# A change to a kernel

A Trainium2 kernel in raw Bass. Each change is traced through the code before it is run; then its result is given, and at the end why.

## The inputs

From the reference program:

~~~python
D_MODEL = 1024
BATCH = 1
SEQ = 512
DEPTH = 2
N_MEM = 256
D_MIX = D_MODEL
D_RWKV = D_MIX // 2
RW_HEAD = 64
RW_HEADS = D_RWKV // RW_HEAD
RW_W_RANK = 64
RW_A_RANK = 64
RW_G_RANK = 128
RW_V_RANK = 32
RW_SPLITS = [D_RWKV, 2 * D_RWKV, 3 * D_RWKV, 3 * D_RWKV + RW_W_RANK, 3 * D_RWKV + RW_W_RANK + RW_A_RANK]
RW_COLS = 3 * D_RWKV + RW_W_RANK + RW_A_RANK + RW_G_RANK
D_S5 = D_MIX - D_RWKV
S5_CH = 16
S5_GROUPS = D_S5 // S5_CH
S5_STATE = 64
D_IN = RW_COLS + D_S5
XA_HEADS = 4
XA_HEAD = D_MODEL // XA_HEADS
PEER_HEADS = 8
PEER_NKEYS = 128
PEER_N = PEER_NKEYS * PEER_NKEYS
PEER_DQ = 256
PEER_DHALF = PEER_DQ // 2
PEER_TOPK = 16
PEER_BLOCK = 128
RMS_EPS = 1e-6
GN_EPS = 64e-5
kernel_name = 'hybrid_rwkv7_s5_peer_memxattn'
~~~

The reference program's inputs, by name, type and shape:

~~~text
x: float32 [1, 512, 1024]
mem: float32 [1, 256, 1024]
norm_mix: float32 [2, 1024]
w_in: float32 [2, 1024, 2304]
rw_mu: float32 [2, 1792]
rw_w0: float32 [2, 512]
rw_w2: float32 [2, 64, 512]
rw_a0: float32 [2, 512]
rw_a2: float32 [2, 64, 512]
rw_g2: float32 [2, 128, 512]
rw_kk: float32 [2, 512]
rw_ka: float32 [2, 512]
rw_rk: float32 [2, 8, 64]
rw_v0: float32 [1, 512]
rw_v1: float32 [1, 1024, 32]
rw_v2: float32 [1, 32, 512]
rw_lnx_g: float32 [2, 512]
rw_lnx_b: float32 [2, 512]
s5_a_re: float32 [2, 32, 64]
s5_a_im: float32 [2, 32, 64]
s5_log_dt: float32 [2, 32]
s5_b_re: float32 [2, 32, 64, 16]
s5_b_im: float32 [2, 32, 64, 16]
s5_c_re: float32 [2, 32, 16, 64]
s5_c_im: float32 [2, 32, 16, 64]
s5_d: float32 [2, 512]
s5_glu_w: float32 [2, 512, 512]
s5_glu_b: float32 [2, 512]
s5_out_g: float32 [2, 512]
w_out: float32 [2, 1024, 1024]
norm_xa: float32 [2, 1024]
norm_mem: float32 [2, 1024]
xa_wq: float32 [2, 1024, 1024]
xa_wk: float32 [2, 1024, 1024]
xa_wv: float32 [2, 1024, 1024]
xa_wo: float32 [2, 1024, 1024]
norm_ffn: float32 [2, 1024]
peer_wq: float32 [2, 1024, 2048]
peer_keys: float32 [2, 8, 2, 128, 128]
peer_u: float32 [2, 16384, 1024]
peer_v: float32 [2, 16384, 1024]
norm_final: float32 [1024]
~~~

## The kernel

This version passes the check below. Parts that the changes do not touch are left out, as marked.

~~~python
import math
from contextlib import ExitStack
import concourse.bass as bass
from concourse import mybir
F32 = mybir.dt.float32
BF16 = mybir.dt.bfloat16
F32R = mybir.dt.float32r
ALU = mybir.AluOpType
ACT = mybir.ActivationFunctionType
AX = mybir.AxisListType
P = 128
D = 1024
KD = D // P
T = 512
DEPTH = 2
N_MEM = 256
D_HALF = 512
KH = D_HALF // P
RW_TILES = 14
IN_TILES = 18
HEADS, HEAD = 8, 64
CH = 64
NCH = T // CH
TB = T // P
S5_PAIRS = 16
S5_C = 16
SC = 8
SN = T // SC
XA_HEADS, XA_HEAD = 4, 256
PH, NKEY, TOPK = 8, 128, 16
HALF_KEYS = NKEY // 2
RMS_EPS, GN_EPS = 1e-6, 64e-5
# ... lines 33 to 47 left out
        self.sem, self.base, self.n = sem, 0, 0
    def at(self, n):
        return self.base + n
# ... lines 51 to 54 left out
        self.nc, self.ctx, self.dram, self.known = nc, ctx, dram, {}
        self.c, self.made = {}, 0
        self.xT = self.vec = self.vectors = None
# ... lines 58 to 73 left out
    def link(ins):
        s.n += 1
        ins.then_inc(s.sem, 1)
        engine.wait_ge(s.sem, s.n)
# ... lines 78 to 91 left out
        link(pool.affine_select(out=wide[:, k, :], in_=hm, compare_op=ALU.is_gt if strict else ALU.is_ge,
                                fill=0.0, base=0, pattern=[[1, P]], channel_multiplier=-1))
        both(c["gram_mask"][:, k, :], wide[:, k, :])
    link(pool.affine_select(out=wide[:, 0, :], in_=hm, compare_op=ALU.is_gt, fill=0.0, base=0,
                            pattern=[[-1, P]], channel_multiplier=1))
# ... lines 97 to 104 left out
        link(pool.affine_select(out=o[:, :, 1, :], in_=o[:, :, 1, :], compare_op=ALU.is_ge, fill=0.0,
                                base=0, pattern=[[-2 * b, P // (2 * b)], [0, b]], channel_multiplier=1))
        link(pool.affine_select(out=o[:, :, 1, :], in_=o[:, :, 1, :], compare_op=ALU.is_gt, fill=0.0,
                                base=b, pattern=[[2 * b, P // (2 * b)], [0, b]], channel_multiplier=-1))
# ... lines 109 to 113 left out
    link(pool.affine_select(out=ev, in_=ev, compare_op=ALU.not_equal, fill=1.0, base=-1,
                            pattern=[[-2, P // 2], [0, 1]], channel_multiplier=1))
# ... lines 116 to 118 left out
    squared, summed, meaned, rooted = (pg.counts(f"norm_{n}") for n in ("squared", "summed", "meaned", "rooted"))
# ... lines 120 to 124 left out
        root, rstd = (ctx.enter_context(pg.sbuf(n, [P, T], F32)) for n in ("final_root", "final_rstd"))
        ps = [ctx.enter_context(pg.psum(f"final_ps{b}", [P, T // 2], F32)) for b in range(2)]
        halves = [slice(h * T // 2, (h + 1) * T // 2) for h in range(2)]
# ... lines 128 to 179 left out
    at = VEC[name] + k
# ... lines 181 to 192 left out
        self.high, self.low = (pg.placed(f"{name}_x_{n}", [P, KD, T], F32R, at) for n, at in (("high", high), ("low", low)))
# ... lines 194 to 198 left out
def vec(pg, name):
    n = {"mu": RW_TILES}.get(name, KD if name.startswith("norm") else KH)
    return pg.vec[:, VEC[name]:VEC[name] + n]
def mixer(pg, layer):
    nc, dram = pg.nc, pg.dram
    def buf(own, name, shape):
        return own.enter_context(pg.sbuf(name, shape, F32))
    with ExitStack() as whole:
        mixT = buf(whole, "mixT", [P, KD, T])
        with ExitStack() as rw:
# ... lines 209 to 212 left out
            with ExitStack() as inner:
# ... lines 214 to 219 left out
                e_in = [m[n][:, :, :].rearrange("p t n -> p (t n)").rearrange("p (g a n) -> p g a n", g=4, a=2)
                        for n in ("kk", "lw", "cum", "v")]
                taps = m["ar"][:, :, :, :, :].rearrange("p t b a n -> p (t b a n)").rearrange("p (t k n) -> p t k n", t=4, n=P)
                u_by_step = m["rk"][:, 1].rearrange("p t n -> p (t n)").rearrange("p (t g n) -> p t g n", t=KH, g=4)
# ... lines 224 to 226 left out
                s_sum = buf(inner, "s5_sum", [P, 4, 4, 2, SN])
            rounded = {n: rw.enter_context(pg.sbuf(f"{n}_rounded", sh, F32R)) for n, sh in shared.items()}
            buf(rw, "states_kept", [P, 2, NCH, KH, HEAD])
            rounded["sum"] = rw.enter_context(pg.sbuf("sum_rounded", [P, KH, T], F32R))
            st["both"] = states
# ... lines 232 to 238 stand in the diff
    lw, cum, e, av, kk = (m[n] for n in ("lw", "cum", "e", "av", "kk"))
    rT, kT, gate, uT = rk[:, 0], rk[:, 1], mixT[:, 0:KH, :], mixT[:, KH:KD, :]
    p_end = m["p_end"]
    squared, summed, meaned, rooted = (pg.counts(f"norm_{n}") for n in ("squared", "summed", "meaned", "rooted"))
# ... lines 243 to 248 left out
    small_loaded, squashed, cleared = pg.counts("lora_loaded"), pg.counts("lora_squashed"), pg.counts("cleared")
    low, low_taken = pg.counts("lora_summed"), pg.counts("lora_taken")
    v1_summed, v1_taken, v2_summed, v2_taken = (pg.counts(n) for n in ("v1_summed", "v1_taken", "v2_summed", "v2_taken"))
    first_loaded, first_stored = pg.counts("v_first_loaded"), pg.counts("v_first_stored")
    kk_made, kk_squared, kk_summed, kk_rooted = (pg.counts(n) for n in ("kk_made", "heads_squared", "heads_summed", "heads_rooted"))
    kk_turned, kk_widened, kk_spread, kk_scaled = pg.counts("turned"), pg.counts("heads_widened"), pg.counts("spread"), pg.counts("kk_scaled")
# ... lines 255 to 257 left out
             [wag[:, i, :] for i in range(2)]
# ... lines 259 to 265 stand in the diff
        buf("in_x_room", [P, KD, T])
        raw = [buf(f"in_w{b}", [P, D]) for b in range(IN_RAW)]
        wh, wl = ([buf(f"in_w_{n}{b}", [P, D], F32R) for b in range(IN_SPLIT)] for n in ("high", "low"))
        raw_of = lambda j: first["raw"][j] if j < 2 else raw[j % IN_RAW]
# ... lines 270 to 285 stand in the diff
            def load(j):
# ... lines 287 to 291 left out
            sp.dma_start(wa[0:64], dram["w2"][layer]).then_inc(small_loaded.sem, 16)
            sp.dma_start(wa[64:128], dram["a2"][layer]).then_inc(small_loaded.sem, 16)
# ... lines 294 to 300 stand in the diff
                    sp.dma_start(dram["xa_k"][1][:, k0:k1, :], pg.k_out[:, k0:k1, :]).then_inc(k_stored.sem, 16)
                for l in range(DEPTH):
                    own = slice(l * S5_PAIRS, (l + 1) * S5_PAIRS)
# ... lines 304 to 310 left out
            if layer == 0:
# ... lines 312 to 314 left out
                sp.wait_ge(k_stored.sem, k_stored.at(16 * len(K_PARTS)))
# ... lines 316 to 321 stand in the diff
        @block.tensor
        def _(pe):
            def tile(j):
# ... lines 325 to 327 left out
                for n, k in enumerate(PLANE_ORDER):
# ... lines 329 to 333 left out
                    w = slice(k * P, (k + 1) * P)
# ... lines 335 to 352 stand in the diff
                    pe.wait_ge(small_loaded.sem, small_loaded.at(16 * small))
                if j in LORA_AFTER:
# ... lines 355 to 377 stand in the diff
                    pe.wait_ge(v1_taken.sem, v1_taken.at(1))
                    for t in (0, 1) if j == 11 else (2, 3):
                        if t >= 2:
                            pe.wait_ge(v2_taken.sem, v2_taken.at(t - 1))
                        pe.matmul(ps[(4, 7)[t % 2]][:, :], v2[:, t * P:(t + 1) * P], vl[:, :], start=True, stop=True) \
# ... lines 383 to 390 left out
        def _(act):
            def high(j):
# ... lines 393 to 395 left out
                    act.wait_ge(loaded[j % IN_RAW].sem, loaded[j % IN_RAW].at(16 * ((j - 2) // IN_RAW + 1)))
# ... lines 397 to 415 stand in the diff
                scaled_high(act, pg, ahead, "norm_mix", PLANE_ORDER[n], layer).then_inc(x_high_made.sem, 1)
            for n in range(ready["squares"], KD):
# ... lines 418 to 421 left out
            act.activation(root, rstd, ACT.Sqrt).then_inc(rooted.sem, 1)
            for j in range(IN_TILES):
                if j + IN_SPLIT < IN_TILES:
                    high(j + IN_SPLIT)
                if j == 2:
                    act.wait_ge(shifted.sem, shifted.at(2))
                    act.activation(wag[:, 1, :], wag[:, 1, :], ACT.Sigmoid)
                    act.activation(wag[0:64, 0, :], wag[0:64, 0, :], ACT.Tanh).then_inc(squashed.sem, 1)
                if j in LORA_AFTER:
                    take_lora(j - 3, LORA_AFTER[j])
                if j in (5, 6):
                    for t in (2 * (j - 5), 2 * (j - 5) + 1):
                        act.wait_ge(kk_made.sem, kk_made.at(t + 1))
                        act.activation(kk_sq[:, t, :], kk[:, t, :], ACT.Square).then_inc(kk_squared.sem, 1)
                if j == 7:
                    act.wait_ge(logs_made.sem, logs_made.at(1))
                    act.activation(lw[:, :, :], lw[:, :, :], ACT.Exp, scale=DECAY_SCALE).then_inc(exps_made.sem, 1)
# ... lines 439 to 449 stand in the diff
                    act.wait_ge(b_made.sem, b_made.at(1))
                    for t in (0, 1) if j == 12 else (2, 3):
                        act.wait_ge(v2_summed.sem, v2_summed.at(t + 1))
                        act.activation(av[:, t, :], ps[(4, 7)[t % 2]][:, :], ACT.Sigmoid, bias=vec(pg, "v0")[:, t:t + 1]) \
                            .then_inc(v2_taken.sem, 1)
        @block.vector
        def _(dve):
# ... lines 457 to 508 left out
            dve.tensor_scalar(rstd, ps[7][:, :], 1.0 / D, RMS_EPS, ALU.mult, ALU.add).then_inc(meaned.sem, 1)
            if layer:
                dve.wait_ge(small_loaded.sem, small_loaded.at(16 * small))
                dve.tensor_tensor(v1[:, :, :], v1[:, :, :], gain.rearrange("p (k a) -> p k a", a=1).to_broadcast([P, KD, 32]), ALU.mult) \
                    .then_inc(v1_scaled.sem, 1)
            dve.wait_ge(rooted.sem, rooted.at(1))
            link(dve.reciprocal(rstd, root))
            dve.wait_ge(cleared.sem, cleared.at(1))
            for j in range(IN_TILES):
# ... lines 518 to 522 left out
                if 2 <= j < 6:
                    t = j - 2
# ... lines 525 to 531 stand in the diff
                        last = dve.tensor_tensor_scan(cum[:, t, :], pg.c["chunk_keep"][:, :], lw[:, t, :], 0.0, ALU.mult, ALU.add)
# ... lines 533 to 539 stand in the diff
                    dve.wait_ge(low_taken.sem, low_taken.at(12))
                    for t in range(KH):
                        last = dve.tensor_scalar(ka[:, t, :], av[:, t, :], -1.0, vec(pg, "ka")[:, t:t + 1], ALU.add, ALU.mult)
                    link(last)
# ... lines 544 to 551 stand in the diff
                    receive((2, 3))
                if j == 10:
                    for t in range(KH):
                        dve.wait_ge(kk_spread.sem, kk_spread.at(t + 1))
                        last = dve.tensor_tensor(kk[:, t, :], kk[:, t, :], wide[t][:, :], ALU.mult)
# ... lines 557 to 586 left out
                if j == 16:
                    dve.wait_ge(rk_summed.sem, rk_summed.at(1))
                    for t in range(KH):
                        last = dve.tensor_tensor(e[:, t, :], wide[t][:, :], v[:, t, :], ALU.mult)
                    link(last)
    for s, n in ((squared, KD), (summed, 1), (meaned, 1), (rooted, 1), (v1_scaled, 1 if layer else 0), (x_high_made, KD), (x_low_made, KD),
                 (squares_added, KD - 1), (first_raw_loaded[0], 16), (first_raw_loaded[1], 16),
                 (high_made, IN_TILES), (low_made, IN_TILES), (in_summed, IN_TILES), (in_taken, IN_TILES), (shifted, RW_TILES),
                 (small_loaded, 16 * small), (squashed, 1), (cleared, 1), (low, 12), (low_taken, 12), (kk_made, KH), (kk_squared, KH),
                 (kk_summed, 1), (kk_rooted, 1), (kk_turned, 1), (kk_widened, 1), (kk_spread, KH), (kk_scaled, 1), (logs_made, 1), (exps_made, 3),
                 (rk_made, 1), (rk_summed, 1), (heads_scaled, 1), (b_made, 1)):
        s.passed(n)
    for s, n in ((v1_summed, 1), (v1_taken, 1), (v2_summed, KH), (v2_taken, KH), (first_loaded, 16)) if layer else \
# ... lines 600 to 618 left out
def rwkv_chunks(pg, layer, r, st, ps, e_in, first_taps, uT, u_by_step):
# ... lines 620 to 624 left out
    taps_loaded = pg.counts("s5_taps_loaded")
    with ExitStack() as ctx:
        def buf(name, shape):
            return [ctx.enter_context(pg.sbuf(f"{name}{s}", shape, F32)) for s in range(SEATS)]
        tok = buf("tok", [P, 2, 5, P])
        gram = buf("gram", [P, 4, 4, CH])
        low, inner = (buf(n, [P, 4, CH]) for n in ("low", "inner"))
# ... lines 632 to 634 left out
        halves = [(h, slice(64 * h, 64 * h + 64)) for h in range(2)]
# ... lines 636 to 803 left out
                        dve.tensor_tensor(st["rq"][:, p, tb * P:(tb + 1) * P].rearrange("p (c n) -> p c n", c=2), ends[:, :, q, 1, :],
                                          r["ar"][:, p, tb, 1, :].rearrange("p (c n) -> p c n", c=2), ALU.add)
# ... lines 806 to 852 left out
HALF_TILES = [("glu", i) for i in range(4)] + [("first", i) for i in range(7)] + [("second", i) for i in range(7)] + \
# ... lines 854 to 856 left out
MAP_PIECES = [(part, k0) for part in (1, 0) for k0 in (0, SC // 2)]
def mixer_tail(pg, layer, m, st, banks, e_in, u_by_step, s_sum, taps, rounded, mixT):
    nc, dram = pg.nc, pg.dram
    y, rq, hh, bonus = st["y"], st["rq"], st["hh"], m["e"]
# ... lines 861 to 867 left out
    squared, var_summed, varied, rooted = (pg.counts(n) for n in ("heads_squared", "heads_summed", "gn_varied", "heads_rooted"))
    turned, widened, spread, spread_taken = (pg.counts(n) for n in ("turned", "heads_widened", "spread", "gn_spread_taken"))
    in_loaded = [pg.counts(f"s5_in_loaded{t}") for t in range(4)]
    s_in, s_taken = pg.counts("s5_in_summed"), pg.counts("s5_in_taken")
    turns_loaded, taps_loaded = pg.counts("s5_loaded"), pg.counts("s5_taps_loaded")
    map_loaded, map_made = [pg.counts(f"s5_map_loaded{b}") for b in range(2)], pg.counts("s5_map_made")
    x_made, y_in, skipped, cleared = (pg.counts(n) for n in ("s5_states_made", "s5_y_summed", "s5_skipped", "cleared"))
# ... lines 875 to 884 left out
    with ExitStack() as ctx:
        def buf(name, shape, dt=F32):
# ... lines 887 to 898 stand in the diff
        both = rounded["ar"][:, :, :, :, :].rearrange("p t b a n -> p (t b a n)").rearrange("p (a t n) -> p a t n", a=2, n=T)
# ... lines 900 to 913 stand in the diff
        @block.sync
        def _(sp):
            def load(j):
                kind, i = HALF_TILES[j]
# ... lines 918 to 922 left out
            sp.wait_ge(taps_loaded.sem, taps_loaded.at(16))
            sp.dma_start(taps[:, 2:4], dram["s5_taps"][layer][:, 2:4]).then_inc(taps_loaded.sem, 16)
            sp.dma_start(taps[:, 0], dram["s5_taps"][layer][:, 0]).then_inc(taps_loaded.sem, 16)
            sp.dma_start(turns[:, :, :, :], dram["s5_turns"][layer]).then_inc(turns_loaded.sem, 16)
            for n in range(len(MAP_PIECES)):
                part, k0 = MAP_PIECES[n]
                if n >= 2:
                    sp.wait_ge(map_made.sem, map_made.at(n - 1))
                sp.dma_start(packed[n % 2][:, :, :, :], dram["s5_g"][layer][:, part, k0:k0 + SC // 2]).then_inc(map_loaded[n % 2].sem, 16)
# ... lines 932 to 934 left out
            for j in range(NHALF, len(HALF_TILES)):
                load(j)
                if j == 13:
                    sp.wait_ge(out_summed.sem, out_summed.at(1))
# ... lines 939 to 944 stand in the diff
            def taps_of(some):
                for j in some:
                    t, k = j // SC, j % SC
                    pe.matmul(yps[t][:, k:SC, :], taps[:, t, k, :], u8[:, t, 0:SC - k, :],
                              start=(k == 0), stop=False, skip_group_check=True)
            def half_tile(j, k0=0, k1=KH):
                kind, i = HALF_TILES[j]
# ... lines 952 to 965 left out
            halves = [(h, slice(64 * h, 64 * h + 64)) for h in range(2)]
            def s5_in(some):
                for j in some:
                    t, g, part = j // 8, j // 2 % 4, j % 2
                    if g == part == 0:
# ... lines 971 to 978 stand in the diff
                if n >= 2:
                    pe.wait_ge(stepped.sem, stepped.at(n - 1))
                for p in range(KH):
                    for h, hs in halves:
                        last = pe.matmul(step_ps[hs, p, :], st["f"][hs, n, p, :], hh[hs, n - 1, p, :], start=True, stop=True)
# ... lines 984 to 987 left out
            pe.wait_ge(taps_loaded.sem, taps_loaded.at(48))
            taps_of(range(2 * SC, 3 * SC))
            for t in range(KH):
                pe.wait_ge(s_taken.sem, s_taken.at(t + 1))
                for n in range(1, NCH):
                    for h, hs in halves:
                        last = pe.matmul(at_front[t][hs, n * CH:(n + 1) * CH], hh[hs, n - 1, t, :],
                                         rq[hs, t, n * CH:(n + 1) * CH], start=True, stop=True)
                last.then_inc(y_summed.sem, 1)
            taps_of(range(3 * SC, 3 * SC + 4))
            for t in range(KH):
                pe.wait_ge(y_added.sem, y_added.at(t + 1))
# ... lines 1000 to 1013 stand in the diff
                        q, rows = 4 * t + g, slice(32 * g, 32 * g + 32)
                        last = pe.matmul(yps[t][rows, k, :], out_map[part][:, k, q, :], x[:, part, q, 0:SN],
# ... lines 1016 to 1029 stand in the diff
            s5_out(3, 0)
            pe.wait_ge(x_made.sem, x_made.at(2))
            for t in range(KH):
                s5_out(t, 1).then_inc(y_in.sem, 1)
# ... lines 1034 to 1040 left out
            for j in range(4, 8):
                pe.wait_ge(skipped.sem, skipped.at(j - 3))
# ... lines 1043 to 1052 left out
        def _(act):
# ... lines 1054 to 1067 left out
            def widen(n):
                part, k0 = MAP_PIECES[n]
                act.wait_ge(map_loaded[n % 2].sem, map_loaded[n % 2].at(16 * (n // 2 + 1)))
                for h in range(2):
                    last = act.activation(out_map[part][:, k0:k0 + SC // 2, :, 16 * h:16 * h + 16], packed[n % 2][:, :, :, :], ACT.Copy,
                                          scale=pg.c["head_ones"][:, HEAD * h:HEAD * h + 1])
                last.then_inc(map_made.sem, 1)
            widen(0)
            widen(1)
            act.wait_ge(s_in.sem, s_in.at(1))
            for g in range(4):
                act.activation(s_sum[:, :, g].rearrange("p t a n -> p t (a n)"), in_ps[g][:, :].rearrange("p (t n) -> p t n", n=P),
                               ACT.Copy).then_inc(s_taken.sem, 1)
# ... lines 1081 to 1085 left out
            for t in range(KH):
# ... lines 1087 to 1097 stand in the diff
                act.wait_ge(glu_high.sem, glu_high.at(2 * t + 1))
                split_high(act, rhs["glu"][0][:, t, :], yT[:, t, :]).then_inc(glu_high.sem, 1)
            for i in range(KH):
# ... lines 1101 to 1104 left out
                act.activation(glu[:, i, :], place["glu"][i][:, :], ACT.Sigmoid, bias=vec(pg, "glu_b")[:, i:i + 1]).then_inc(gated.sem, 1)
# ... lines 1106 to 1124 left out
        def _(dve):
# ... lines 1126 to 1133 left out
            def turn(j):
                q = slice(8 * (j % 2), 8 * (j % 2) + 8)
                pairs = s_sum[:, :, :, :, :].rearrange("p t g a n -> p (t g) a n")[:, q]
                out, part, by = ((tmp[:, 0], 0, rotr), (tmp[:, 1], 1, roti), (sc[:, 0], 0, roti), (sc[:, 1], 1, rotr))[j // 2]
# ... lines 1138 to 1145 left out
            for t in range(KH):
                dve.wait_ge(y_summed.sem, y_summed.at(t + 1))
                dve.tensor_tensor(y[:, t, CH:T], y[:, t, CH:T], at_front[t][:, CH:T], ALU.add).then_inc(y_added.sem, 1)
# ... lines 1149 to 1159 left out
            scan = lambda part: dve.tensor_tensor_scan(pairs(sc[:, part]), pairs(keep), pairs(rot[:, part]), 0.0, ALU.mult, ALU.add)
            scan(0)
# ... lines 1162 to 1171 stand in the diff
            dve.tensor_tensor(x[:, 1, :, 1:SN + 1], rot[:, 0], rot[:, 1], ALU.add).then_inc(x_made.sem, 1)
            for t in range(KH):
                dve.wait_ge(spread.sem, spread.at(t + 1))
                last = dve.scalar_tensor_tensor(out=y[:, t, :], in0=y[:, t, :], scalar=vec(pg, "lnx_g")[:, t:t + 1],
# ... lines 1176 to 1179 left out
            for t in range(KH):
                dve.wait_ge(y_in.sem, y_in.at(t + 1))
                dve.scalar_tensor_tensor(out=yT[:, t, :], in0=uT[:, t, :], scalar=vec(pg, "s5_d")[:, t:t + 1], in1=ps[4 + t][:, :],
                                         op0=ALU.mult, op1=ALU.add).then_inc(skipped.sem, 1)
# ... lines 1184 to 1244 left out
            take(seconds[7])
            dve.wait_ge(taken.sem, taken.at(KD))
    for s, n in ((moved, NCH - 2), (stepped, NCH - 2), (y_summed, KH), (y_added, KH), (mean_summed, KH), (centred, KH), (squared, KH),
                 (var_summed, 1), (varied, 1), (rooted, 1), (turned, 1), (widened, 1), (spread, KH), (spread_taken, KH),
                 (turns_loaded, 16), (taps_loaded, 48), (map_loaded[0], 32), (map_loaded[1], 32), (map_made, len(MAP_PIECES)), (x_made, 2), (y_in, KH), (skipped, KH), (cleared, 1),
                 (high_made, len(HALF_TILES)), (low_made, len(HALF_TILES)), (summed, len(HALF_TILES)), (taken, KD),
                 (glu_high, 2 * KH), (glu_low, KH), (mix_made, KD), (mix_high, KD), (mix_low, KD), (gated, KH), (multiplied, KH), (gated_added, KH - 1),
                 (s_in, 1), (s_taken, 4), *((in_loaded[t], IN_LOADS[t]) for t in range(4)), (out_squared, KH), (out_summed, 1), (out_meaned, 1), (out_rooted, 1)):
        s.passed(n)
    for j in range(len(HALF_TILES)):
        loaded[j % NHALF].passed(16)
SMALL = 24
RING = 4
KGROUPS = {"b": ((0, 4), (4, 8)), "c": ((0, 3), (3, 6), (6, 9))}
PROLOGUE_TILES = [(x, l, i) for x, l in (("k", 0), ("v", 0), ("v", 1), ("k", 1)) for i in range(KD)]
# ... lines 1260 to 1263 left out
def prologue(pg):
    nc, c, dram = pg.nc, pg.c, pg.dram
    LQ = DEPTH * S5_PAIRS
    basics_made, made, cleared, taps_cleared = (pg.counts(n) for n in ("basics_made", "constants_made", "cleared", "taps_cleared"))
    pool_step, vec_step = pg.counts("pool_step"), pg.counts("vec_step")
    vec_loaded, small_loaded, raw_loaded = pg.counts("vectors_loaded"), pg.counts("s5_small_loaded"), pg.counts("s5_loaded")
# ... lines 1270 to 1272 left out
    squared, summed, meaned, rooted = (pg.counts(f"norm_{n}") for n in ("squared", "summed", "meaned", "rooted"))
# ... lines 1274 to 1288 left out
        def buf(name, shape):
            return ctx.enter_context(pg.sbuf(name, shape, F32))
# ... lines 1291 to 1295 left out
        root, rstd = buf("mem_root", [P, N_MEM]), buf("mem_rstd", [P, N_MEM])
# ... lines 1297 to 1299 left out
        small = buf("s5_small", [P, SMALL, LQ])
# ... lines 1301 to 1306 left out
        both = buf("s5_both", [P, 2, 4, S5_PAIRS, 16])
# ... lines 1308 to 1325 left out
            sp.dma_start(pg.vectors[:, :, :], dram["vec"].rearrange("l p n -> p l n")).then_inc(vec_loaded.sem, 16)
# ... lines 1327 to 1362 left out
                    sp.dma_start(pg.xT[:, k:k + 2, :], dram["xT"][:, k:k + 2, :]).then_inc(x_loaded.sem, 16)
# ... lines 1364 to 1727 left out
            split_low(dve, ahead_tile["low"][:, :], ahead_tile["raw"][0][:, :], ahead_tile["high"][:, :]).then_inc(low_made.sem, 1)
# ... lines 1729 to 1746 left out
XA_RING, XA_OWN = 3, 4
XA_UNITS = [(hd, tb) for hd in range(XA_HEADS) for tb in range(TB)]
def cross_attention(pg, layer):
    nc, dram = pg.nc, pg.dram
# ... lines 1751 to 1758 left out
    squared, squares_summed, meaned, rooted = (pg.counts(f"norm_{n}") for n in ("squared", "summed", "meaned", "rooted"))
# ... lines 1760 to 1764 left out
        def buf(name, shape, offset, dt=F32):
            return pg.placed(name, shape, dt, offset)
        v, kT, qT = buf("xa_v", [P, 2, D], 41376), buf("xa_k", [P, KD, N_MEM], 49568), buf("xa_q", [P, KD, T], 57760)
        ahead, after = pg.to_xa, pg.to_peer
# ... lines 1769 to 1772 left out
        probT, rstd, root = buf("xa_probT", [P, 2, 2, T], 90528), buf("xa_rstd", [P, T], 188960), buf("xa_root", [P, T], 191008)
        prob, stats = buf("xa_prob", [P, 2, N_MEM], 193056), buf("xa_stats", [P, 3, units], 195104)
        ps = [ctx.enter_context(pg.psum(f"xa_ps{b}", [P, T], F32)) for b in range(8)]
# ... lines 1776 to 2023 left out
RAWQ = 4
# ... lines 2025 to 2042 left out
DOWN = list(range(NKEY - KEPT, NKEY)) + list(range(NKEY - KEPT))
# ... lines 2044 to 2058 left out
STREAM = stream_order()
UPS = len(STREAM)
# ... lines 2061 to 2077 left out
    onehots_made, spread, gates_taken = pg.counts("onehots_made"), pg.counts("spread"), pg.counts("gates_taken")
# ... lines 2079 to 2083 left out
    squared, meaned, rooted, squares_summed = (pg.counts(f"norm_{n}") for n in ("squared", "meaned", "rooted", "summed"))
# ... lines 2085 to 2087 left out
    after, follows = pg.to_front, layer + 1 < DEPTH
# ... lines 2089 to 2096 left out
        def buf(name, shape, dt=F32, own=ctx):
            return own.enter_context(pg.sbuf(name, shape, dt))
# ... lines 2099 to 2141 left out
        ps = [ctx.enter_context(pg.psum(f"peer_ps{b}", [P, T], F32)) for b in range(KD)]
# ... lines 2143 to 2315 left out
                pe.matmul(ps[k][:, TD:T], own_sum[:, k * P:(k + 1) * P], pg.c["ident"][:, :], start=True, stop=True).then_inc(own_turned.sem, 1)
# ... lines 2317 to 2662 left out
                split_low(dve, ahead_tile["low"][:, :], ahead_tile["raw"][0][:, :], ahead_tile["high"][:, :]).then_inc(low_made.sem, 1)
# ... lines 2664 to 2697 left out
def build(nc, dram, out):
    with ExitStack() as ctx:
        def keep(name, shape, dt=F32):
            return ctx.enter_context(nc.sbuf_tensor(name, shape, dt))
        pg = Program(nc, ctx, dram)
        pg.xT = keep("xT", [P, KD, T])
        pg.vectors = keep("vec", [P, DEPTH, NVEC])
# ... lines 2705 to 2708 left out
        pg.to_front = Ahead(pg, "front", 212960, 143904, (115232, 117280), 113184)
        for high, low, raw1, of in ((45472, 61856, 57760, 0), (45472, 49568, 53664, 1)):
            pg.front_tile.append({"raw": [pg.placed(f"front_tile{of}_w{b}", [P, D], F32, at) for b, at in ((0, 41376), (1, raw1))],
                                  "high": pg.placed(f"front_tile{of}_high", [P, D], F32R, high),
                                  "low": pg.placed(f"front_tile{of}_low", [P, D], F32R, low)})
        pg.rot, pg.keep = pg.placed("s5_rot", [P, 2, DEPTH * S5_PAIRS, SN], F32, 70176), pg.placed("s5_keep", [P, DEPTH * S5_PAIRS, SN], F32, 86560)
        pg.k_out = pg.placed("mem_sq", [P, KD, N_MEM], F32, 49568)
        prologue(pg)
        pg.to_xa = Ahead(pg, "xa", 207648, 143904, (224032,), 226080)
        pg.to_peer = Ahead(pg, "peer", 212960, 196576, (147680,), 145632)
        pg.xa_tile = [pg.placed(f"xa_first_{n}", [P, D], dt, at)
                      for n, dt, at in (("w", F32, 176672), ("high", F32R, 168480), ("low", F32R, 172576))]
        pg.peer_tiles = [pg.placed(f"peer_tile{b}", [P, D], F32, 74144 + b * 4096) for b in range(NRAW)]
        pg.peer_split = [pg.placed(f"peer_tile_{n}", [P, D], F32R, at) for n, at in (("high", 86432), ("low", 98720))]
        for layer in range(DEPTH):
# ... lines 2724 to 2791 left out
~~~

## The check

Each version is built for the chip and then run in the instruction-level simulator with its race detector on. The run must end, and the outputs must be finite and agree with the reference within bounds. A version can fail by a data race, a semaphore race, a deadlock, NaN or inf, wrong values, a read of memory that it has not written, or a refusal by the build. The simulator fills memory that was never written with NaN and refuses most reads of bytes that still belong to an earlier tile. The race detector takes semaphore waits and drains, with what follows from them, as order. Queue order serves between TensorE's matmuls and transposes, except in the row-tile case below; on another engine it does not order a compute instruction's write after an earlier compute instruction's read, whatever the distance. It also counts as data races, when nothing orders them, two engines on one PSUM bank and 32-partition quadrant, reads included; two matmuls from different row tiles of one tiling mode into one bank and quadrant; and two Pool instructions in which different Q7 cores both read or both write the same 16 partitions, the cores being counted from each operand's start partition. A wait on an engine's compute instruction covers its earlier compute instructions. Most reads of SBUF or PSUM bytes last written under another tensor's name are refused, padding included.

## Change 1, to the kernel above

~~~diff
--- before.py
+++ after.py
@@ -232,7 +232,14 @@
             mixer_tail(pg, layer, m, st, banks, e_in, u_by_step, s_sum, taps, rounded, mixT)
 IN_ORDER = (12, 13, 4, 5, 6, 7, 0, 1, 2, 3, 8, 9, 10, 11, 14, 15, 16, 17)
 IN_RAW, IN_SPLIT, IN_ZB = 3, 3, 3
-LORA_AFTER = {3: "w", 4: "a", 5: "g"}
+LORA_AFTER = {3: (("w", 0), ("a", 0), ("w", 1), ("a", 1)), 4: (("w", 2), ("a", 2), ("w", 3), ("a", 3)),
+              5: tuple(("g", t) for t in range(4))}
+def head_rows(act, pg, out):
+    for tb in range(TB):
+        rows = slice(32 * tb, 32 * tb + 32)
+        own = pg.c["ident"][rows, 32 * tb:32 * tb + 2 * KH].rearrange("p (h a) -> p h a", a=1)
+        last = act.activation(out[rows, :].rearrange("p (h n) -> p h n", n=HEAD), own.to_broadcast([32, 2 * KH, HEAD]), ACT.Copy)
+    return last
 def front(pg, layer, m):
     nc, dram = pg.nc, pg.dram
     mixT, v, rk, wag, ar = m["mixT"], m["v"], m["rk"], m["wag"], m["ar"]
@@ -259,7 +266,7 @@
     gain, mu = vec(pg, "norm_mix"), vec(pg, "mu")
     ahead, first, ready = pg.to_front, pg.front_tile[layer], READY[layer]
     place = lambda j: (2, 3, 0, 1)[j] if j < 4 else j % 2
-    small = 3 + 2 * (layer > 0)
+    small = 3 + 5 * (layer > 0)
     with ExitStack() as ctx:
         def buf(name, shape, dt=F32):
             return ctx.enter_context(pg.sbuf(name, shape, dt))
@@ -270,16 +277,17 @@
         high_of = lambda j: wh[j % IN_SPLIT] if j else first["high"]
         low_of = lambda j: wl[j % IN_SPLIT] if j else first["low"]
         zb = [buf(f"zb{b}", [P, T + 1]) for b in range(IN_ZB)]
-        turned = buf("kk_root", [P, TB, 2 * KH])
+        turned, pick = buf("kk_root", [P, P]), buf("kk_pick", [P, 62])
         root, rstd = v[:, 0, :], buf("in_rstd", [P, T])[:, :]
         scratch = ar[:, :, :, :, :].rearrange("p t b a n -> p (t b a n)").rearrange("p (x t n) -> p x t n", x=2, n=T)
         kk_sq, ka = scratch[:, 0], scratch[:, 1]
         wa, g2 = scratch[:, 1, 0, :], scratch[:, 1, 1, :]
         if layer:
-            v1, v2, vl = buf("v1", [P, KD, 32]), buf("v2", [32, T]), buf("vl", [32, T])
+            v1, v2, vl = buf("v1", [P, KD, 32]), buf("v2", [P, T]), buf("vl", [P, T])
         ps = [ctx.enter_context(pg.psum(f"front_ps{b}", [P, T], F32)) for b in range(8)]
         wide = [ps[b] for b in (2, 3, 5, 6)]
-        sums = ps[4][:, 0:TB * 2 * KH].rearrange("p (b h) -> p b h", b=TB)
+        lora_ps = wide
+        sums = ps[4][:, 0:P]
         block = ctx.enter_context(nc.Block())
         @block.sync
         def _(sp):
@@ -294,7 +302,8 @@
             sp.dma_start(g2, dram["g2"][layer]).then_inc(small_loaded.sem, 16)
             if layer:
                 sp.dma_start(v1[:, :, :], dram["v1"][layer - 1]).then_inc(small_loaded.sem, 16)
-                sp.dma_start(v2[:, :], dram["v2"][layer - 1]).then_inc(small_loaded.sem, 16)
+                for c in range(4):
+                    sp.dma_start(v2[32 * c:32 * c + 32, :], dram["v2"][layer - 1]).then_inc(small_loaded.sem, 16)
             load(4)
             if layer == 0:
                 for k0, k1 in K_PARTS:
@@ -316,6 +325,11 @@
                 sp.wait_ge(turns_stored.sem, turns_stored.at(32 * DEPTH))
         @block.gpsimd
         def _(pool):
+            pool.memset(pick[:, 0:30], 0.0)
+            pool.memset(pick[:, 32:62], 0.0)
+            for h in range(2):
+                pool.memset(pick[64 * h:64 * h + 64, 30 + h:31 + h], 1.0)
+                pool.memset(pick[64 * h:64 * h + 64, 31 - h:32 - h], 0.0)
             for b in range(IN_ZB):
                 last = pool.memset(zb[b][:, 0:1], 0.0)
             last.then_inc(cleared.sem, 1)
@@ -335,18 +349,18 @@
                     last = product(pe, ps[place(j)][:, :], (high_of(j)[:, w], low_of(j)[:, w]), (ahead.high[:, k, :], ahead.low[:, k, :]),
                                    n == 0, n == KD - 1)
                 last.then_inc(in_summed.sem, 1)
-            def lora(n, kind):
+            def lora(n, some):
                 pe.wait_ge(squashed.sem, squashed.at(1))
                 if n == 0:
                     pe.wait_ge(in_taken.sem, in_taken.at(2))
-                for t in range(KH):
-                    x = 4 * n + t
-                    if x >= 2:
-                        pe.wait_ge(low_taken.sem, low_taken.at(x - 1))
+                for i, (kind, t) in enumerate(some):
+                    x = 4 * n + i
+                    if x >= 4:
+                        pe.wait_ge(low_taken.sem, low_taken.at(x - 3))
                     cols = slice(t * P, (t + 1) * P)
                     lhs, rhs = {"w": (wa[0:64, cols], wag[0:64, 0, :]), "a": (wa[64:128, cols], wag[64:128, 0, :]),
                                 "g": (g2[:, cols], wag[:, 1, :])}[kind]
-                    pe.matmul(ps[2 + x % 2][:, :], lhs, rhs, start=True, stop=True).then_inc(low.sem, 1)
+                    pe.matmul(lora_ps[x % 4][:, :], lhs, rhs, start=True, stop=True).then_inc(low.sem, 1)
             for j in range(IN_TILES):
                 tile(j)
                 if j == 2:
@@ -355,23 +369,26 @@
                     if j == 5 and layer:
                         pe.wait_ge(v1_scaled.sem, v1_scaled.at(1))
                         for k in range(KD):
-                            last = pe.matmul(ps[7][0:32, :], v1[:, k, :], pg.xT[:, k, :], start=(k == 0), stop=(k == KD - 1))
+                            last = pe.matmul(ps[7][32 * (k % 4):32 * (k % 4) + 32, :], v1[:, k, :], pg.xT[:, k, :],
+                                             start=(k < 4), stop=(k >= 4))
                         last.then_inc(v1_summed.sem, 1)
                         pe.wait_ge(v1_summed.sem, v1_summed.at(1))
                     lora(j - 3, LORA_AFTER[j])
                 if j == 7:
                     pe.wait_ge(kk_squared.sem, kk_squared.at(KH))
-                    heads = pg.c["head_ones"][:, :].rearrange("p (h n) -> p h n", n=HEAD)[:, :, 0]
-                    for tb in range(TB):
-                        for t in range(KH):
-                            last = pe.matmul(sums[:, tb, 2 * t:2 * t + 2], kk_sq[:, t, tb * P:(tb + 1) * P], heads, start=True, stop=True)
+                    pe.wait_ge(cleared.sem, cleared.at(1))
+                    for t in range(KH):
+                        for tb in range(TB):
+                            last = pe.matmul(sums[32 * tb:32 * tb + 32, :], pick[:, 30 - 2 * t:62 - 2 * t], kk_sq[:, t, tb * P:(tb + 1) * P],
+                                             start=(t == 0), stop=(t == KH - 1))
                     last.then_inc(kk_summed.sem, 1)
                 if j == 9:
+                    pe.wait_ge(kk_turned.sem, kk_turned.at(1))
                     pe.wait_ge(kk_widened.sem, kk_widened.at(1))
                     pe.wait_ge(low_taken.sem, low_taken.at(12))
                     for t in range(KH):
                         for tb in range(TB):
-                            last = pe.matmul(wide[t][:, tb * P:(tb + 1) * P], kk_sq[:, tb, t * P:(t + 1) * P], pg.c["ident"][:, :],
+                            last = pe.matmul(wide[t][:, tb * P:(tb + 1) * P], kk_sq[32 * tb:32 * tb + 32, 0, t * P:(t + 1) * P], turned[32 * tb:32 * tb + 32, :],
                                              start=True, stop=True)
                         last.then_inc(kk_spread.sem, 1)
                 if j in (11, 14) and layer:
@@ -397,19 +414,19 @@
                 if j >= IN_SPLIT:
                     act.wait_ge(in_summed.sem, in_summed.at(j - IN_SPLIT + 1))
                 split_high(act, high_of(j)[:, :], raw_of(j)[:, :]).then_inc(high_made.sem, 1)
-            def take_lora(n, kind):
-                for t in range(KH):
-                    x = 4 * n + t
+            def take_lora(n, some):
+                for i, (kind, t) in enumerate(some):
+                    x = 4 * n + i
                     act.wait_ge(low.sem, low.at(x + 1))
                     if kind == "g":
                         if layer and t == 0:
                             act.wait_ge(v1_summed.sem, v1_summed.at(1))
-                        act.activation(gate[:, t, :], ps[2 + x % 2][:, :], ACT.Copy).then_inc(low_taken.sem, 1)
+                        act.activation(gate[:, t, :], lora_ps[x % 4][:, :], ACT.Copy).then_inc(low_taken.sem, 1)
                     else:
                         out, bias = {"w": (lw, "w0"), "a": (av, "a0")}[kind]
                         if layer == 0 and kind == "a" and t == 0:
                             act.wait_ge(turns_stored.sem, turns_stored.at(32 * DEPTH))
-                        act.activation(out[:, t, :], ps[2 + x % 2][:, :], ACT.Sigmoid, bias=vec(pg, bias)[:, t:t + 1]) \
+                        act.activation(out[:, t, :], lora_ps[x % 4][:, :], ACT.Sigmoid, bias=vec(pg, bias)[:, t:t + 1]) \
                             .then_inc(low_taken.sem, 1)
             high(1)
             for n in range(ready["highs"], KD):
@@ -439,11 +456,8 @@
                     act.activation(e[:, :, :], cum[:, :, :], ACT.Exp, scale=DECAY_SCALE).then_inc(exps_made.sem, 1)
                 if j == 8:
                     act.wait_ge(kk_summed.sem, kk_summed.at(1))
-                    act.activation(turned[:, :, :], sums, ACT.Sqrt).then_inc(kk_rooted.sem, 1)
-                    act.wait_ge(kk_turned.sem, kk_turned.at(1))
-                    act.activation(kk_sq.rearrange("p b (h n) -> p b h n", n=HEAD),
-                                   turned[:, :, :].rearrange("p b (h a) -> p b h a", a=1).to_broadcast([P, TB, 2 * KH, HEAD]), ACT.Copy) \
-                        .then_inc(kk_widened.sem, 1)
+                    act.activation(turned[:, :], sums, ACT.Sqrt).then_inc(kk_rooted.sem, 1)
+                    head_rows(act, pg, kk_sq[:, 0, :]).then_inc(kk_widened.sem, 1)
                     act.wait_ge(exps_made.sem, exps_made.at(2))
                     act.activation(cum[:, :, :], cum[:, :, :], ACT.Exp, scale=-DECAY_SCALE).then_inc(exps_made.sem, 1)
                 if j in (12, 15) and layer:
@@ -525,7 +539,7 @@
                     dve.wait_ge(shifted.sem, shifted.at(j + 1))
                     dve.tensor_scalar(kk[:, t, :], kT[:, t, :], vec(pg, "kk")[:, t:t + 1], None, ALU.mult).then_inc(kk_made.sem, 1)
                 if j == 5:
-                    dve.wait_ge(low_taken.sem, low_taken.at(4))
+                    dve.wait_ge(low_taken.sem, low_taken.at(8))
                     if layer == 0:
                         dve.wait_ge(turns_stored.sem, turns_stored.at(32 * DEPTH))
                     for t in range(KH):
@@ -533,7 +547,7 @@
                     link(last)
                 if j == 6 and layer:
                     dve.wait_ge(v1_summed.sem, v1_summed.at(1))
-                    dve.tensor_tensor(vl[:, :], ps[7][0:32, :], rstd[0:32], ALU.mult).then_inc(v1_taken.sem, 1)
+                    dve.tensor_tensor(vl[:, :], ps[7][:, :], rstd, ALU.mult).then_inc(v1_taken.sem, 1)
                 if j == 6:
                     dve.tensor_tensor(lw[:, :, :], cum[:, :, :], lw[:, :, :], ALU.subtract).then_inc(logs_made.sem, 1)
                 if j == 7:
@@ -544,8 +558,8 @@
                     link(dve.scalar_tensor_tensor(out=kT, in0=ka, scalar=1.0, in1=kT, op0=ALU.add, op1=ALU.mult))
                 if j == 8:
                     dve.wait_ge(kk_rooted.sem, kk_rooted.at(1))
-                    link(dve.tensor_scalar(turned[:, :, :], turned[:, :, :], 1e-12, None, ALU.max))
-                    dve.reciprocal(turned[:, :, :], turned[:, :, :]).then_inc(kk_turned.sem, 1)
+                    link(dve.tensor_scalar(turned[:, :], turned[:, :], 1e-12, None, ALU.max))
+                    dve.reciprocal(turned[:, :], turned[:, :]).then_inc(kk_turned.sem, 1)
                 if j == 9:
                     dve.wait_ge(exps_made.sem, exps_made.at(2))
                     link(dve.tensor_copy(p_end[:, :, :], chunks(e[:, :, :])[:, :, :, CH - 1]))
@@ -887,12 +901,13 @@
             return ctx.enter_context(pg.sbuf(name, shape, dt))
         turns, x = buf("s5_turns", [P, 3, S5_PAIRS, SN]), buf("s5_x", [P, 2, S5_PAIRS, SN + 1])
         wl = [buf(f"half_low{b}", [P, HT], F32R) for b in range(NHALF)]
-        first_high, root, rstd = buf("first_high", [P, KH, T], F32R), buf("gn_root", [P, TB, 2 * KH]), buf("glu_rstd", [P, T])
+        first_high, rstd = buf("first_high", [P, KH, T], F32R), buf("glu_rstd", [P, T])
         rot, sc, tmp = (flat(m[n][:, :, :]).rearrange("p (a q n) -> p a q n", a=2, n=SN) for n in ("kk", "lw", "cum"))
         out_map = [st["both"][:, :, :, :, :].rearrange("p a c t n -> p (a c t n)").rearrange("p (k q c) -> p k q c", k=SC, c=32),
                    buf("s5_map", [P, SC, S5_PAIRS, 32])]
         packed = [buf("s5_map_packed", [P, SC // 2, S5_PAIRS, 16]),
                   m["wag"][:, :, :].rearrange("p a n -> p (a n)").rearrange("p (k q c) -> p k q c", k=SC // 2, c=16)]
+        root, pick = buf("gn_root", [P, P]), buf("gn_pick", [P, 62])
         raw = [flat(m["v"][:, :, :])[:, b * HT:(b + 1) * HT] for b in range(NHALF)]
         wh = [flat(rounded["rk"][:, 1])[:, b * HT:(b + 1) * HT] for b in range(NHALF)]
         glu_rhs = [rounded[n][:, :, :] for n in ("kk", "lw")]
@@ -900,14 +915,13 @@
         rhs = {"glu": glu_rhs, "second": [both[:, 0], both[:, 1]],
                "first": [first_high[:, :, :], rounded["sum"][:, :, :]]}
         glu = turns[:, :, :, :].rearrange("p a q n -> p (a q n)")[:, 0:KH * T].rearrange("p (t n) -> p t n", n=T)
-        wide = rq.rearrange("p t n -> p (t n)").rearrange("p (b n) -> p b n", n=T)
         rotr, roti, keep = (turns[:, j] for j in range(3))
         ps = [banks[b // 2][:, b % 2, :] for b in TAIL_BANKS]
         at_front = [ps[b] for b in (1, 2, 3, 0)]
         step_ps = ps[4][:, 0:KH * HEAD].rearrange("p (t n) -> p t n", n=HEAD)
         in_ps = at_front
         yps = [ps[4 + t][:, :].rearrange("p (s n) -> p s n", s=SC) for t in range(KH)]
-        sums = ps[0][:, 0:TB * 2 * KH].rearrange("p (b h) -> p b h", b=TB)
+        sums = ps[0][:, 0:P]
         place = {"glu": at_front, "first": [ps[b] for b in (4, 5, 6, 7, 1, 2, 3, 0)]}
         place["second"] = place["first"]
         block = ctx.enter_context(nc.Block())
@@ -939,6 +953,11 @@
                     sp.dma_start(pg.xa_tile[0][:, :], dram["xa_wq"][layer, 0]).then_inc(ahead_loaded.sem, 16)
         @block.gpsimd
         def _(pool):
+            pool.memset(pick[:, 0:30], 0.0)
+            pool.memset(pick[:, 32:62], 0.0)
+            for h in range(2):
+                pool.memset(pick[64 * h:64 * h + 64, 30 + h:31 + h], 1.0)
+                pool.memset(pick[64 * h:64 * h + 64, 31 - h:32 - h], 0.0)
             pool.memset(x[:, :, :, 0:1], 0.0).then_inc(cleared.sem, 1)
         @block.tensor
         def _(pe):
@@ -971,8 +990,9 @@
                         pe.wait_ge(in_loaded[t].sem, in_loaded[t].at(IN_LOADS[t]))
                     bank = in_ps[g][:, t * P:(t + 1) * P].rearrange("p (a n) -> p a n", a=2)
                     for b in range(2):
-                        last = pe.matmul(bank[:, part, :], e_in[t][:, g, part, b * P:(b + 1) * P], u_by_step[:, t, g, b * SN:(b + 1) * SN],
-                                         start=(b == 0), stop=(b == 1))
+                        for h, hs in halves:
+                            last = pe.matmul(bank[hs, part, :], e_in[t][:, g, part, b * P + 64 * h:b * P + 64 * h + 64],
+                                             u_by_step[:, t, g, b * SN:(b + 1) * SN], start=(b == 0), stop=(b == 1))
                 return last
             groups, each = 4 * 4 * 2, -(-4 * 4 * 2 // (NCH - 2))
             for n in range(1, NCH - 1):
@@ -1000,14 +1020,13 @@
                 pe.matmul(at_front[t][:, :], pg.c["head_ones"][:, :], y[:, t, :], start=True, stop=True).then_inc(mean_summed.sem, 1)
             taps_of(range(3 * SC + 4, 4 * SC))
             pe.wait_ge(squared.sem, squared.at(KH))
-            heads = pg.c["head_ones"][:, :].rearrange("p (h n) -> p h n", n=HEAD)[:, :, 0]
-            for tb in range(TB):
-                for t in range(KH):
-                    last = pe.matmul(sums[:, tb, 2 * t:2 * t + 2], rq[:, t, tb * P:(tb + 1) * P], heads, start=True, stop=True)
-                if tb < TB - 1:
-                    taps_of(range(tb, tb + 1))
+            pe.wait_ge(cleared.sem, cleared.at(1))
+            for t in range(KH):
+                for tb in range(TB):
+                    last = pe.matmul(sums[32 * tb:32 * tb + 32, :], pick[:, 30 - 2 * t:62 - 2 * t], rq[:, t, tb * P:(tb + 1) * P],
+                                     start=(t == 0), stop=(t == KH - 1))
             last.then_inc(var_summed.sem, 1)
-            taps_of(range(TB - 1, SC))
+            taps_of(range(0, SC))
             def s5_out(t, part):
                 for k in range(SC):
                     for g in range(4):
@@ -1016,14 +1035,14 @@
                                          start=False, stop=part == 1, skip_group_check=True)
                 return last
             pe.wait_ge(map_made.sem, map_made.at(len(MAP_PIECES)))
-            pe.wait_ge(cleared.sem, cleared.at(1))
             pe.wait_ge(x_made.sem, x_made.at(1))
             s5_out(0, 0)
             s5_out(1, 0)
+            pe.wait_ge(turned.sem, turned.at(1))
             pe.wait_ge(widened.sem, widened.at(1))
             for t in range(KH):
                 for tb in range(TB):
-                    last = pe.matmul(at_front[t][:, tb * P:(tb + 1) * P], wide[:, tb, t * P:(t + 1) * P], pg.c["ident"][:, :],
+                    last = pe.matmul(at_front[t][:, tb * P:(tb + 1) * P], rq[32 * tb:32 * tb + 32, 0, t * P:(t + 1) * P], root[32 * tb:32 * tb + 32, :],
                                      start=True, stop=True)
                 last.then_inc(spread.sem, 1)
             s5_out(2, 0)
@@ -1087,11 +1106,8 @@
                 act.wait_ge(centred.sem, centred.at(t + 1))
                 act.activation(rq[:, t, :], y[:, t, :], ACT.Square).then_inc(squared.sem, 1)
             act.wait_ge(varied.sem, varied.at(1))
-            act.activation(root[:, :, :], root[:, :, :], ACT.Sqrt).then_inc(rooted.sem, 1)
-            act.wait_ge(turned.sem, turned.at(1))
-            act.activation(wide.rearrange("p b (h n) -> p b h n", n=HEAD),
-                           root[:, :, :].rearrange("p b (h a) -> p b h a", a=1).to_broadcast([P, TB, 2 * KH, HEAD]), ACT.Copy) \
-                .then_inc(widened.sem, 1)
+            act.activation(root[:, :], root[:, :], ACT.Sqrt).then_inc(rooted.sem, 1)
+            head_rows(act, pg, rq[:, 0, :]).then_inc(widened.sem, 1)
             for t in range(KH):
                 act.wait_ge(skipped.sem, skipped.at(t + 1))
                 act.activation(yT[:, t, :], yT[:, t, :], ACT.Gelu_apprx_tanh).then_inc(glu_high.sem, 1)
@@ -1162,10 +1178,10 @@
             link(scan(1))
             dve.tensor_tensor(tmp[:, 0], sc[:, 0], rotr, ALU.mult)
             dve.wait_ge(var_summed.sem, var_summed.at(1))
-            dve.tensor_scalar(root[:, :, :], sums, 1.0 / HEAD, GN_EPS, ALU.mult, ALU.add).then_inc(varied.sem, 1)
+            dve.tensor_scalar(root[:, :], sums, 1.0 / HEAD, GN_EPS, ALU.mult, ALU.add).then_inc(varied.sem, 1)
             link(dve.tensor_tensor(tmp[:, 1], sc[:, 1], roti, ALU.mult))
             dve.wait_ge(rooted.sem, rooted.at(1))
-            dve.reciprocal(root[:, :, :], root[:, :, :]).then_inc(turned.sem, 1)
+            dve.reciprocal(root[:, :], root[:, :]).then_inc(turned.sem, 1)
             dve.tensor_tensor(x[:, 0, :, 1:SN + 1], tmp[:, 0], tmp[:, 1], ALU.subtract).then_inc(x_made.sem, 1)
             dve.tensor_tensor(rot[:, 0], sc[:, 0], roti, ALU.mult)
             link(dve.tensor_tensor(rot[:, 1], sc[:, 1], rotr, ALU.mult))
~~~

### Trace

1. The hunks, in order.
- `LORA_AFTER` interleaves "w" and "a". New `head_rows` has ACT copy `ident` rows into `out[rows, :]`.
- `small` becomes 8 for layer 1, and `v2` is loaded by four DMAs on `small_loaded`.
- `turned` becomes [P, P], `pick` [P, 62] is new, `v2` and `vl` become [P, T], `lora_ps = wide` (ps 2, 3, 5, 6), and `sums = ps[4][:, 0:P]`.
- Pool memsets build `pick` before `cleared`.
- `lora` and `take_lora` cycle four banks and wait on `low_taken.at(x - 3)`.
- The `v1` product is split over four quadrants of `ps[7]`.
- The head sums use `pick` as the stationary operand, one quadrant per `tb`.
- The spread matmuls in `front` take 32-row operands into `wide[t]`, with a new wait on `kk_turned`.
- ACT drops its `kk_turned` wait and calls `head_rows`. DVE waits `low_taken.at(8)`, and the `vl` product covers 128 partitions.
- `mixer_tail` gets the same `root`, `pick`, sums, spread and `head_rows` changes, `s5_in` is split into output halves, and the `cleared` wait moves earlier.

2. Space and counts. `v2` and `vl` keep 2048 bytes per partition. `turned` grows from 128 to 512 bytes and `pick` adds 248; the growth is small and the total cannot be formed. In layer 1 the DMAs on `small_loaded` are w2, a2, g2, v1 and four of v2, which is 8 = 3 + 5. Both printed waits use the full `16 * small`, so no partial count is waited on.

3. Pool memsets on `pick`. Do two memsets touch the same bytes? The first two write columns 0:30 and 32:62. At h = 0, partitions 0:64 get column 30 = 1 and column 31 = 0. At h = 1, partitions 64:128 get column 31 = 1 and column 30 = 0. All bytes are disjoint and all 62 columns are written. The check also counts different Q7 cores writing the same 16 partitions, with cores counted from the operand's start partition. The first memset starts at partition 0, so partitions 64:80 fall to core 4. The h = 1 memsets start at partition 64, so the same partitions fall to core 0. No semaphore wait stands between them, and the Trainium skill, "GPSIMD Engine Reference", says consecutive Pool instructions are no barrier between cores. By the check's wording this pair is a race, disjoint columns notwithstanding. It executes at the start of `front`, layer 0.

4. LoRA banks. x = 0..3 are (w,0), (a,0), (w,1), (a,1) into ps 2, 3, 5, 6. The "w" operands start at partition 0 and the "a" operands at 64, so they are different row tiles, but the parity of x keeps each kind on its own banks: "w" on ps 2 and 5, "a" on ps 3 and 6. At x = 4 the wait `low_taken.at(1)` covers the ACT read of x = 0 from ps 2. At x = 11 the wait `low_taken.at(8)` covers x = 7 on ps 6. `in_taken.at(2)` frees ps 2 and 3, since `place` puts tiles 0 and 1 there. Any earlier use of ps 5 and 6 would be in lines left out. The last "w" is x = 6, so DVE needs seven takes, and `low_taken.at(8)` gives them. ACT takes x = 4..7 at j = 4, before DVE needs them at j = 5, and no cycle appears in the printed lines.

5. The `v1` product. k = 0 writes `ps[7][0:32]` with start, k = 3 writes 96:128 with start, k = 4 adds into 0:32, and k = 7 adds into 96:128. The Trainium skill, "PSUM — Partial Sum Buffer", says a first matmul clears bits only in its bank on the quadrants it writes, so the four groups are independent. These are column tiles with 128 contraction rows. `vl` then holds four partial sums scaled by `rstd`, and `v2`, repeated four times, adds them in the 128-row product. The arithmetic holds.

6. Head sums at j = 7. For t = 0 the slice `pick[:, 30:62]` has its ones in local columns 0 and 1. For t = 3 the slice 24:56 has them in columns 6 and 7. Output row 32·tb + 2t + h gets the sum of head 2t + h, and rows 8..31 get zeros. Start is set at t = 0 once per quadrant. All of `sums` is written, zeros pass through Sqrt and `max` with 1e-12, and the reciprocal 1e12 is finite. The `cleared.at(1)` wait orders PE after Pool.

7. `head_rows` overwrites `kk_sq[:, 0, :]`, which the sums read. ACT first waits `kk_summed.at(1)`, attached to the last of those matmuls, which closes it. Rows 8..31 of each quadrant copy zeros from `ident`, so the 1e12 entries are multiplied by zero. PE now waits on both `kk_turned` and `kk_widened`, which replaces the ACT wait that was removed.

8. Spread at j = 9. For t = 0 the output is `wide[0]`, ps 2, one bank of 512 fp32. tb = 0 writes columns 0:128 on all 128 partitions with operands `kk_sq[0:32, ...]` and `turned[0:32, :]`. tb = 1 writes columns 128:256 of the same bank from partitions 32:64, and tb = 3 writes 384:512 from 96:128. The operand start partition sets the row tile, so these are four row tiles of one 32-row mode, writing the same bank in all four quadrants. Is there a wait between them? The inner loop holds none, and `last.then_inc(kk_spread.sem, 1)` follows only tb = 3. Queue order does not serve across row tiles, and the check names this pair as a data race. It recurs for t = 1..3 on ps 3, 5 and 6, on every schedule.

9. `mixer_tail`, briefly. The Pool memsets repeat the pattern of step 3. In `s5_in` the halves write partitions 0:64 and 64:128 with full-row operands, and b = 0 starts each half before b = 1 adds, in separate quadrants. The `cleared` wait moves earlier on PE and still precedes `s5_out`. `head_rows` into `rq[:, 0, :]` follows `varied.at(1)`, which follows `var_summed`. Unused rows of `root` are 1/sqrt(`GN_EPS`), finite. The spread into `at_front[t]` from `rq[32 * tb:32 * tb + 32, ...]` has the same four unsynchronised row tiles per bank as step 8.

10. Weighing. Counts, values and written bytes close. No printed operand breaks a build rule: tile positions sit at 0, 32, 64 and 96 and match the operands. The Pool core pair of step 3 comes first in time and rests on a literal reading of the rule. The row-tile writes of step 8 are certain and are met at j = 9 of `front` in layer 0. Both belong to the same class, so the run is expected to stop on a data race.

Verdict before the run: it fails with a data race (chance of passing: 4 in 100).

### Result

The version failed with a data race.

~~~text
RaceCondition: Serialization hazard (Pool instruction with Q7 core 4 writing SBUF partitions 64-79 then Pool instruction with Q7 core 0 writing SBUF partitions 64-79): the earlier instruction is Pool instruction #75 and engine Pool is only synchronized with Pool instructions through #73 when the current instruction issues; two Q7 cores both reading, or both writing, the same 16 SBUF partitions at the same time can corrupt data and hang the Pool engine (seen on trn2 hardware). Make the Pool engine wait for the earlier instruction's completion before it issues the current one.
Earlier instruction:
I-1663 :  PL Memset out=[dt.float32@kk_pick_98_set+32:[[62, 128], [1, 30]]] mode=Const constant=0 
Current instruction:
I-1666 :  PL Memset out=[dt.float32@kk_pick_98_set+3999:[[62, 64], [1, 1]]] mode=Const constant=1065353216 
~~~

## Trying a fix

Step 3 found it: I-1663, Pool #75, is the columns 32:62 memset, core 4 on partitions 64-79; I-1666 starts at partition 64, column 31, core 0. `pick` needs partition-0 starts throughout, since the `zb` and `x` memsets follow. Steps 8 and 9 get waits between row tiles.

~~~diff
--- before.py
+++ after.py
@@ -328,7 +328,5 @@
             pool.memset(pick[:, 0:30], 0.0)
             pool.memset(pick[:, 32:62], 0.0)
-            for h in range(2):
-                pool.memset(pick[64 * h:64 * h + 64, 30 + h:31 + h], 1.0)
-                pool.memset(pick[64 * h:64 * h + 64, 31 - h:32 - h], 0.0)
+            pool.tensor_copy(pick[:, 30:32], pg.c["head_ones"][:, :].rearrange("p (h n) -> p h n", n=HEAD)[:, :, 0])
             for b in range(IN_ZB):
                 last = pool.memset(zb[b][:, 0:1], 0.0)
@@ -387,9 +385,13 @@
                     pe.wait_ge(kk_widened.sem, kk_widened.at(1))
                     pe.wait_ge(low_taken.sem, low_taken.at(12))
-                    for t in range(KH):
-                        for tb in range(TB):
+                    for tb in range(TB):
+                        for t in range(KH):
                             last = pe.matmul(wide[t][:, tb * P:(tb + 1) * P], kk_sq[32 * tb:32 * tb + 32, 0, t * P:(t + 1) * P], turned[32 * tb:32 * tb + 32, :],
                                              start=True, stop=True)
-                        last.then_inc(kk_spread.sem, 1)
+                            if tb == TB - 1:
+                                last.then_inc(kk_spread.sem, 1)
+                        if tb < TB - 1:
+                            last.then_inc(kk_spread.sem, 1)
+                            pe.wait_ge(kk_spread.sem, kk_spread.at(tb + 1))
                 if j in (11, 14) and layer:
                     pe.wait_ge(v1_taken.sem, v1_taken.at(1))
@@ -567,5 +569,5 @@
                 if j == 10:
                     for t in range(KH):
-                        dve.wait_ge(kk_spread.sem, kk_spread.at(t + 1))
+                        dve.wait_ge(kk_spread.sem, kk_spread.at(TB + t))
                         last = dve.tensor_tensor(kk[:, t, :], kk[:, t, :], wide[t][:, :], ALU.mult)
                     link(last)
@@ -608,5 +610,5 @@
                  (high_made, IN_TILES), (low_made, IN_TILES), (in_summed, IN_TILES), (in_taken, IN_TILES), (shifted, RW_TILES),
                  (small_loaded, 16 * small), (squashed, 1), (cleared, 1), (low, 12), (low_taken, 12), (kk_made, KH), (kk_squared, KH),
-                 (kk_summed, 1), (kk_rooted, 1), (kk_turned, 1), (kk_widened, 1), (kk_spread, KH), (kk_scaled, 1), (logs_made, 1), (exps_made, 3),
+                 (kk_summed, 1), (kk_rooted, 1), (kk_turned, 1), (kk_widened, 1), (kk_spread, TB - 1 + KH), (kk_scaled, 1), (logs_made, 1), (exps_made, 3),
                  (rk_made, 1), (rk_summed, 1), (heads_scaled, 1), (b_made, 1)):
         s.passed(n)
@@ -956,7 +958,5 @@
             pool.memset(pick[:, 0:30], 0.0)
             pool.memset(pick[:, 32:62], 0.0)
-            for h in range(2):
-                pool.memset(pick[64 * h:64 * h + 64, 30 + h:31 + h], 1.0)
-                pool.memset(pick[64 * h:64 * h + 64, 31 - h:32 - h], 0.0)
+            pool.tensor_copy(pick[:, 30:32], pg.c["head_ones"][:, :].rearrange("p (h n) -> p h n", n=HEAD)[:, :, 0])
             pool.memset(x[:, :, :, 0:1], 0.0).then_inc(cleared.sem, 1)
         @block.tensor
@@ -1041,9 +1041,13 @@
             pe.wait_ge(turned.sem, turned.at(1))
             pe.wait_ge(widened.sem, widened.at(1))
-            for t in range(KH):
-                for tb in range(TB):
+            for tb in range(TB):
+                for t in range(KH):
                     last = pe.matmul(at_front[t][:, tb * P:(tb + 1) * P], rq[32 * tb:32 * tb + 32, 0, t * P:(t + 1) * P], root[32 * tb:32 * tb + 32, :],
                                      start=True, stop=True)
-                last.then_inc(spread.sem, 1)
+                    if tb == TB - 1:
+                        last.then_inc(spread.sem, 1)
+                if tb < TB - 1:
+                    last.then_inc(spread.sem, 1)
+                    pe.wait_ge(spread.sem, spread.at(tb + 1))
             s5_out(2, 0)
             s5_out(3, 0)
@@ -1188,5 +1192,5 @@
             dve.tensor_tensor(x[:, 1, :, 1:SN + 1], rot[:, 0], rot[:, 1], ALU.add).then_inc(x_made.sem, 1)
             for t in range(KH):
-                dve.wait_ge(spread.sem, spread.at(t + 1))
+                dve.wait_ge(spread.sem, spread.at(TB + t))
                 last = dve.scalar_tensor_tensor(out=y[:, t, :], in0=y[:, t, :], scalar=vec(pg, "lnx_g")[:, t:t + 1],
                                                 in1=at_front[t][:, :], op0=ALU.mult, op1=ALU.mult)
@@ -1262,5 +1266,5 @@
             dve.wait_ge(taken.sem, taken.at(KD))
     for s, n in ((moved, NCH - 2), (stepped, NCH - 2), (y_summed, KH), (y_added, KH), (mean_summed, KH), (centred, KH), (squared, KH),
-                 (var_summed, 1), (varied, 1), (rooted, 1), (turned, 1), (widened, 1), (spread, KH), (spread_taken, KH),
+                 (var_summed, 1), (varied, 1), (rooted, 1), (turned, 1), (widened, 1), (spread, TB - 1 + KH), (spread_taken, KH),
                  (turns_loaded, 16), (taps_loaded, 48), (map_loaded[0], 32), (map_loaded[1], 32), (map_made, len(MAP_PIECES)), (x_made, 2), (y_in, KH), (skipped, KH), (cleared, 1),
                  (high_made, len(HALF_TILES)), (low_made, len(HALF_TILES)), (summed, len(HALF_TILES)), (taken, KD),
~~~

Every Pool operand in both blocks now starts at partition 0, and `head_ones` supplies the same two columns of ones and zeros. Three PE waits separate the four row tiles; the last round gives counts 4 to 7, matched by `TB + t` and `TB - 1 + KH`. No space is added. The risks are a left-out wait on `spread`, and a further fault, such as in the interleaved LoRA row tiles. Neither shows in printed lines, so a pass is likelier than not. Chance of passing: 77 in 100.

The patched version passed the check.

The run confirms the `pick` columns copied from `head_ones`, the new counts and the values; the patched version was not run on a chip. It cures the Pool pair and gives up the overlap of the four row tiles, in `front` and `mixer_tail`. No run tested the spread hunks alone. "`pick` needs partition-0 starts throughout" is false: a Pool wait between the starts would also serve.

## Why change 1 failed

The rule comes from the check: Q7 cores are counted from each operand's start partition, and two cores writing the same 16 partitions with no Pool wait or drain to order them count as a race, whatever the columns. Before the change, the printed Pool memsets in these two blocks, `zb[b][:, 0:1]` and `x[:, :, :, 0:1]`, all started at partition 0, so the cores agreed. The message reports possible corruption and hangs on trn2.

The trace in hindsight. Step 3 decided it. It paired the h = 1 memsets with `pick[:, 0:30]`; the message names `pick[:, 32:62]`, which has the same start partition. One summary line of step 1 is false for `take_lora`: only `lora` waits on `low_taken.at(x - 3)`, while `take_lora` waits on `low.at(x + 1)`; nothing later rests on it.

The doubt in step 10, "rests on a literal reading of the rule", is settled: the rule applied as worded.

The second fault, four row tiles in one bank (steps 8 and 9), was never reported by a run. The patched version puts a PE wait after each of the first three `tb` rounds, so it passed without showing whether the check would have refused the old order.

Step 2 (space total), step 4 (ps 5 and 6) and step 7 (contents of `ident`) rested on left-out lines. The pass bears out all three as far as the check reaches.

To carry over. When a change adds Pool instructions with no semaphore wait between them, compare the start partitions of their operands. Two reads, or two writes, in which different cores, counted from those starts, cover the same 16 partitions count as a race in this check when nothing orders them, even when their columns are disjoint.
